# A change to a kernel

A Trainium2 kernel in raw Bass. Each change is traced through the code before it is run; then its result is given, and at the end why.

## The inputs

From the reference program:

~~~python
D_MODEL = 1024
BATCH = 1
SEQ = 256
DEPTH = 1
DEC_BATCH = 1
DEC_SEQ = 1024
PAST_LEN = 128
D_A = 1024
A_CHUNK = 128
A_GROUPS = 8
A_GROUP_DIM = D_A // A_GROUPS
D_B = 1024
B_HEAD_DIM = 128
B_HEADS = D_B // B_HEAD_DIM
B_CHUNK = 16
N_EXPERTS = 16
EXPERT_FF = 1024
CAPACITY_FACTOR = 2
EPS = 1e-6
SPLIT_SIZES = (D_A, D_A, D_B, D_B, D_B, D_B, D_B, D_MODEL, D_MODEL)
D_IN = 2 * D_A + 5 * D_B + 2 * D_MODEL
kernel_name = "hybrid_gmlp_hgrn2_ec_encoder"
_drawn_inputs = setup_inputs
def setup_inputs(seed: int = 0) -> dict:
    key = jax.random.key(seed)
    ks = jax.random.split(key, 20)
    f32 = jnp.float32
    def nrm(k, shape, scale):
        return jax.random.normal(k, shape, f32) * scale
    return {
        'x_prompt': nrm(ks[0], (BATCH, SEQ, D_MODEL), 1.0),
        'x_sample': nrm(ks[1], (DEC_BATCH, DEC_SEQ, D_MODEL), 1.0),
        'norm1_g': 1.0 + nrm(ks[2], (DEPTH, D_MODEL), 0.02),
        'w_in': nrm(ks[3], (DEPTH, D_MODEL, D_IN), D_MODEL ** -0.5),
        'a_vnorm_g': 1.0 + nrm(ks[4], (DEPTH, D_A), 0.02),
        'a_spatial_w': nrm(ks[5], (DEPTH, A_GROUPS, A_CHUNK, A_CHUNK), A_CHUNK ** -0.5),
        'a_spatial_b': 1.0 + nrm(ks[6], (DEPTH, A_GROUPS, A_CHUNK), 0.02),
        'b_lb_logits': 1.0 + nrm(ks[7], (2, DEPTH, D_B), 0.1),
        'b_onorm_g': 1.0 + nrm(ks[8], (DEPTH, B_HEAD_DIM), 0.02),
        'w_branch_a': nrm(ks[9], (DEPTH, D_A, D_MODEL), D_A ** -0.5),
        'w_branch_b': nrm(ks[10], (DEPTH, D_B, D_MODEL), D_B ** -0.5),
        'w_out': nrm(ks[11], (DEPTH, D_MODEL, D_MODEL), D_MODEL ** -0.5),
        'norm2_g': 1.0 + nrm(ks[12], (DEPTH, D_MODEL), 0.02),
        'w_router': nrm(ks[13], (DEPTH, D_MODEL, N_EXPERTS), D_MODEL ** -0.5),
        'w_exp_gate': nrm(ks[14], (DEPTH, N_EXPERTS, D_MODEL, EXPERT_FF), D_MODEL ** -0.5),
        'w_exp_up': nrm(ks[15], (DEPTH, N_EXPERTS, D_MODEL, EXPERT_FF), D_MODEL ** -0.5),
        'w_exp_down': nrm(ks[16], (DEPTH, N_EXPERTS, EXPERT_FF, D_MODEL), EXPERT_FF ** -0.5),
        'final_g': 1.0 + nrm(ks[17], (D_MODEL,), 0.02),
    }
def setup_inputs(seed=0):
    import zlib
    import numpy as np
    out = dict(_drawn_inputs(seed))
    spreads = {}
    factors = {'a_vnorm_g': 5.754,
     'a_spatial_b': 5.931,
     'b_onorm_g': 4.906,
     'norm2_g': 3.549,
     'final_g': 2.871}
    for name, (base, spread) in spreads.items():
        noise = np.random.default_rng([zlib.crc32(name.encode()), seed]).standard_normal(out[name].shape)
        drawn = base * np.exp(spread * noise) if base else spread * noise
        out[name] = __import__('jax').numpy.asarray(drawn.astype(out[name].dtype))
    for name, factor in factors.items():
        out[name] = (out[name] * factor).astype(out[name].dtype)
    return out
~~~

## The kernel

This version passes the check below. Parts that the changes do not touch are left out, as marked.

~~~python
import math
from contextlib import ExitStack, contextmanager
import concourse.bass as bass
from concourse import mybir
F32 = mybir.dt.float32
F32R = mybir.dt.float32r
U32 = mybir.dt.uint32
U8 = mybir.dt.uint8
ALU = mybir.AluOpType
ACT = mybir.ActivationFunctionType
AX = mybir.AxisListType
P = 128
D = 1024
# ... lines 14 to 17 left out
NT = T // P
NT_PROMPT = T_PROMPT // P
# ... lines 20 to 40 left out
class Stage:
# ... lines 42 to 68 left out
    def stand(self, eng):
        self.waited = self.waited or self.sem("waited")
        eng.sem_inc(self.waited, 1)
    @contextmanager
    def block(self):
        before, Stage.used = Stage.used, []
# ... lines 75 to 85 left out
class WeightStream:
    def __init__(self, st, per, first_tile=None, cuts=EVEN):
# ... lines 88 to 104 left out
        self.loaded = [st.sem(f"w_loaded{i}") for i in range(2)]
# ... lines 106 to 115 left out
    def load(self, sp, r, t, src):
# ... lines 117 to 120 left out
        sp.dma_start(self.raw[self.raw_slot[t]][:], src).then_inc(self.loaded[self.raw_slot[t]], 16)
    def split_hi(self, nc, act, r, t):
# ... lines 123 to 127 left out
        act.wait_ge(self.loaded[rs], 16 * turn)
# ... lines 129 to 149 left out
    def result(self, eng, r, t, part):
        g, c = self.parts * t + part, self.cuts[part]
        eng.wait_ge(self.group_done, self.parts * self.per * r + g + 1 + self.parts * CREDIT)
        return self.out[g % 2][:, 0:c.stop - c.start], self.bank_free[g % 2]
    def moved(self, eng, r, t):
        for b in range(2):
            eng.wait_ge(self.bank_free[b], self.parts * self.per // 2 * r + (self.parts * (t + 1) + 1 - b) // 2 + CREDIT)
# ... lines 157 to 164 left out
    def sp_credit(self, sp):
        if self.prepared:
            sp.sem_inc(self.loaded[0], 16)
def norm_in(nc, C, x_prompt, x_sample, norm1_g, b_lb_logits, b_onorm_g, a_vnorm_g, h_hi, h_lo, next_tile):
    PAIRS = NT // 2
    with Stage(nc, "n1") as st:
        x = st.sb("x", [P, NT, D])
        gain = st.sb("gain", [P, D])
        junk = st.sb("junk", [P, D])
        xn = st.sb("xn", [P, 2, D])
        ssq, var, std, rstd = (st.sb(n, [P, NT]) for n in ("ssq", "var", "std", "rstd"))
# ... lines 176 to 180 left out
        rstd_ready, xn_ready, xT_ready, hi_ready, lo_ready = (st.sem(n) for n in ("rstd_ready", "xn_ready", "xT_ready", "hi_ready", "lo_ready"))
        def load(sp):
            sp.dma_start(x[:, 0:2, :], x_prompt.rearrange("b (t p) d -> p (b t) d", p=P)).then_inc(x_loaded[0], 16)
            sp.dma_start(gain[:], norm1_g.broadcast_to([P, D])).then_inc(gain_loaded, 16)
# ... lines 185 to 189 left out
        with st.block() as block:
# ... lines 191 to 218 left out
            def _(dve):
                def scale(t):
                    dve.wait_ge(ssq_ready, t + 1)
                    nc.vector.tensor_scalar(var[:, t:t + 1], ssq[:, t:t + 1], 1.0 / D, EPS, ALU.mult,
                                            ALU.add).then_inc(var_ready, 1)
                    dve.wait_ge(std_ready, t + 1)
                    nc.vector.reciprocal(rstd[:, t:t + 1], std[:, t:t + 1]).then_inc(rstd_ready, 1)
                    dve.wait_ge(rstd_ready, t + 1)
                    if t >= 2:
                        dve.wait_ge(xT_ready, t - 1)
                    nc.vector.scalar_tensor_tensor(out=xn[:, t % 2, :], in0=x[:, t, :], scalar=rstd[:, t:t + 1],
                                                   in1=gain[:], op0=ALU.mult, op1=ALU.mult).then_inc(xn_ready, 1)
# ... lines 231 to 257 left out
def constants(nc, C, b_lb_logits, b_onorm_g, a_vnorm_g, load_ahead):
    with Stage(nc, "const") as s:
# ... lines 260 to 264 left out
        loaded, filled, half, made, lb_step = (s.sem(n) for n in ("loaded", "filled", "half", "made", "lb_step"))
        expo_ready = s.sem("expo_ready")
        with s.block() as block:
            @block.sync
            def _(sp):
                sp.dma_start(logits[:], b_lb_logits.rearrange("z a (h p) -> p (z a) h", p=P), allow_slow_non_contiguous=True).then_inc(loaded, 16)
                sp.dma_start(C.onorm[:], b_onorm_g.rearrange("a p -> p a"), allow_slow_non_contiguous=True).then_inc(loaded, 16)
                sp.dma_start(C.vnorm[:], a_vnorm_g.rearrange("a (g p) -> p (a g)", p=P), allow_slow_non_contiguous=True).then_inc(loaded, 16)
                load_ahead(sp)
                sp.wait_ge(loaded, 48)
# ... lines 275 to 294 left out
            def _(dve):
# ... lines 296 to 302 left out
                dve.wait_ge(loaded, 48)
# ... lines 304 to 309 left out
                nc.vector.tensor_tensor(prob[:], expo[:], top[:], ALU.mult).then_inc(lb_step, 1)
# ... lines 311 to 313 left out
                nc.vector.tensor_scalar(C.one_minus_lb[:], C.lb[:], -1.0, 1.0, ALU.mult, ALU.add)
# ... lines 315 to 325 left out
def hgrn2(nc, C, w_in, h_hi, h_lo, yb_dram, sg_dram, next_tiles):
    order = (COL_Q, COL_ZF, COL_ZB, COL_I, COL_GO)
    TQ, TZF, TZB, TI, TGO = range(5)
    with Stage(nc, "hg") as st:
# ... lines 330 to 332 left out
        q, vT, v, so, A, Kt_f, Kt_b = (st.sb(n, [P, T]) for n in ("q", "vT", "v", "so", "A", "Kt_f", "Kt_b"))
# ... lines 334 to 439 left out
        def dve_project(dve, r):
            every = [x[:].rearrange("p (n two) -> p n two", two=2) for x in (K_odd, K_even, K_rest)]
            odd, even, rest = every
            for z, (f, k, t) in enumerate(((f_f, odd, TZF), (f_b, even, TZB))):
# ... lines 444 to 446 left out
                nc.vector.tensor_scalar(f[:], f[:], om, lb, ALU.mult, ALU.add).then_inc(s["gates_ready"], 1)
                nc.vector.tensor_scalar(rest[:, :, 1 - z], k[:, :, 1 - z], om, None, ALU.mult).then_inc(s["gates_ready"], 1)
                if z:
                    dve.wait_ge(s["gates_ready"], 6 * r + 2)
                nc.vector.tensor_scalar(odd[:, :, z], k[:, :, z], om, None, ALU.mult).then_inc(s["gates_ready"], 1)
        def dve_output_gate(dve, r):
            W.moved(dve, r, TGO)
            nc.vector.tensor_tensor(so[:], go[:], so[:], ALU.mult).then_inc(s["silu_ready"], 1)
# ... lines 455 to 580 left out
        def k_level(eng, ops, g, j):
            eng.wait_ge(s["K_copied"], LEVELS * g + j)
            eng.wait_ge(s["K_ready"], LEVELS * g + j - 1 + 2 * LEVELS)
            if j > 1:
                eng.wait_ge(s["tot_ready"], 2 * (LEVELS * g + j - 1))
            else:
                eng.wait_ge(s["gla_step"], gla_at(g, DIAG))
            (old, n), (new, _), (rest, _) = quarters(K_at(j), j), quarters(K_at(j + 1), j), quarters(K_rest, j)
            for i in range(n):
# ... lines 590 to 592 left out
                op = ops.tensor_tensor(dst[:, :, i, :], old[:, :, i, :], over(total, 1 << (j - 1)), ALU.mult)
# ... lines 594 to 611 left out
        def dve_start(dve, g):
# ... lines 613 to 617 left out
            nc.vector.tensor_tensor(Q_f[:], q[:], f_f[:], ALU.mult).then_inc(s["Q_ready"], 1)
            nc.vector.tensor_tensor(Q_b[:], q[:], f_b[:], ALU.mult).then_inc(s["Q_ready"], 1)
            for l in range(1, LEVELS + 1):
                if l >= 2:
                    dve.wait_ge(s["tot_ready"], 2 * (LEVELS * g + l - 1))
                for F, tot in ((f_f, tot_f), (f_b, tot_b)):
                    two = level_total(F, tot, l)
                    nc.vector.tensor_tensor(total_of(F, tot, l), two[:, :, 0], two[:, :, 1], ALU.mult).then_inc(s["tot_ready"], 1)
# ... lines 626 to 635 left out
        def dve_level(dve, g, j):
# ... lines 637 to 639 left out
            for Q, F, tot, side in ((Q_f, f_f, tot_f, 1), (Q_b, f_b, tot_b, 0)):
                total = level_total(F, tot, j)
                half = pairs(Q[:], b)[:, :, side, :]
                nc.vector.tensor_tensor(half, half, over(total[:, :, 1 - side], b), ALU.mult).then_inc(s["Q_ready"], 1)
        def dve_states(dve, g):
# ... lines 645 to 649 left out
            for i in range(half):
                for n, c, to, S, tot, first in (runs[i], runs[i + half]):
# ... lines 652 to 656 left out
                    else:
                        nc.vector.scalar_tensor_tensor(out=S[:, to, :], in0=S[:, c, :], scalar=tot[:, c:c + 1],
                                                       in1=Gc[:, n, :], op0=ALU.mult, op1=ALU.add).then_inc(s["S_ready"], 1)
        def dve_output(dve, g):
            dve.wait_ge(s["silu_ready"], g + 1 + CREDIT)
            nc.vector.tensor_scalar(y[:], so[:], C.onorm[:], None, ALU.mult).then_inc(s["so_used"], 1)
# ... lines 663 to 666 left out
            nc.vector.tensor_tensor(y[:], y[:], rt[:], ALU.mult).then_inc(s["y_ready"], 1)
            dve.wait_ge(s["y_ready"], NY * g + 2 + CREDIT)
            y3 = y[:].rearrange("p (c t) -> p c t", t=P)
            nc.vector.tensor_tensor(y3, Gc[:, 0:NT, :], y3, ALU.mult).then_inc(s["y_ready"], 1)
# ... lines 671 to 743 left out
def gmlp(nc, C, w_in, w_s, b_s, h_hi, h_lo, ya_dram, next_tile):
    PER, ROUNDS = 2, GROUPS // 2
    with Stage(nc, "gm") as st:
# ... lines 747 to 756 left out
        var, std, rstd = (st.sb(n, [P, NT]) for n in ("var", "std", "rstd"))
        G = st.ps("G", [P, 6, 4, P])
        Gc = G[:].rearrange("p b c t -> p (b c) t")
        s = {n: st.sem(n) for n in ("v_turned", "v_copied", "v_squared", "v_summed", "var_ready", "std_ready",
                                    "rstd_ready", "vn_ready", "ws_turned", "wsT_ready", "mixed", "mix_scaled",
# ... lines 762 to 800 left out
        def pool_v_round(pool, r):
            for t in range(PER):
# ... lines 803 to 807 left out
                nc.gpsimd.tensor_tensor(sq[t][:], src, src, ALU.mult).then_inc(s["v_squared"], 1)
# ... lines 809 to 853 left out
        def dve_u_round(dve, i):
            for t in range(PER):
# ... lines 856 to 859 left out
                nc.vector.tensor_tensor(chunks(vn[t][:]), vg, over(rstd[:], P), ALU.mult).then_inc(s["vn_ready"], 1)
# ... lines 861 to 863 left out
                nc.vector.scalar_tensor_tensor(out=chunks(ya[t][:]), in0=out, scalar=C.vnorm[:, bass.ds(n, 1)],
                                               in1=bias[t][:].unsqueeze(1).broadcast_to([P, NT, P]),
                                               op0=ALU.mult, op1=ALU.add).then_inc(s["mix_scaled"], 1)
                W.moved(dve, ROUNDS + i, t)
                dve.wait_ge(s["mix_scaled"], n + 1 + CREDIT)
                nc.vector.tensor_tensor(ya[t][:], ya[t][:], act_out[t][:], ALU.mult).then_inc(s["ya_ready"], 1)
        with st.block() as block:
# ... lines 871 to 917 left out
            def _(dve):
# ... lines 919 to 923 left out
                nc.vector.tensor_reduce(var[:], ssq[:].rearrange("p g c -> p c g"), AX.X, ALU.add).then_inc(s["rstd_ready"], 1)
                dve.wait_ge(s["rstd_ready"], 1)
                nc.vector.tensor_scalar(var[:], var[:], 1.0 / D, EPS, ALU.mult, ALU.add).then_inc(s["var_ready"], 1)
                dve.wait_ge(s["std_ready"], 1)
                nc.vector.reciprocal(rstd[:], std[:]).then_inc(s["rstd_ready"], 1)
                dve.wait_ge(s["rstd_ready"], 2)
                with dve.Fori(0, ROUNDS) as i:
                    dve_u_round(dve, i)
class RowSplit:
    def __init__(self, st, src, ring, parts, hi, lo):
# ... lines 934 to 936 left out
        self.loaded = [st.sem(f"row_loaded{b}") for b in range(len(ring))]
        self.hi_ready, self.lo_even, self.lo_odd = (st.sem(n) for n in ("row_hi_ready", "row_lo_even", "row_lo_odd"))
    def load(self, sp):
        for i, (k, c) in enumerate(self.pieces):
# ... lines 941 to 945 left out
            sp.dma_start(self.ring[b], self.src[k * P:(k + 1) * P, c]).then_inc(self.loaded[b], 16)
    def split_hi(self, nc, act, i):
        k, c = self.pieces[i]
        b = i % len(self.ring)
        act.wait_ge(self.loaded[b], 16 * (i // len(self.ring) + 1))
        nc.scalar.activation(self.hi[:, k, c], self.ring[b], ACT.Copy).then_inc(self.hi_ready, 1)
    def split_lo(self, eng, ops, parity, done, start=0, stop=None):
        for i, (k, c) in enumerate(self.pieces):
            if i % 2 == parity and start <= i < (stop or len(self.pieces)):
                eng.wait_ge(self.hi_ready, i + 1)
                ops.tensor_tensor(self.lo[:, k, c], self.ring[i % len(self.ring)], self.hi[:, k, c].bitcast(F32),
                                  ALU.subtract).then_inc(done, 1)
    def ready(self, eng, n=None):
        n = n or len(self.pieces)
        eng.wait_ge(self.lo_even, (n + 1) // 2)
        if n > 1:
            eng.wait_ge(self.lo_odd, n // 2)
def merge(nc, C, name, w_in, col_gate, w_branch, y_dram, m_in, m_out, h_hi, h_lo, next_tile):
    PER = 2
    GATE, BRANCH = 0, 1
    with Stage(nc, name) as st:
# ... lines 967 to 997 left out
        def dve_round(dve, r):
# ... lines 999 to 1002 left out
            for part, c in enumerate(W.cuts):
                out, free = W.result(dve, r, BRANCH, part)
                nc.vector.tensor_tensor(m[:, c], out, sg[:, c], ALU.mult).then_inc(free, 1)
# ... lines 1006 to 1071 left out
def mix_route(nc, C, w_in, w_branch, w_out, y_dram, sg_dram, m_in, x_prompt, x_sample, norm2_g, w_router, x3, h2, w_first, h_hi, h_lo):
    ORDER = tuple(range(NT_PROMPT, NT)) + tuple(range(NT_PROMPT))
    NS = NT - NT_PROMPT
    HALF = D // 2
    WAVES_S, WAVES_P = CAP_S // 8, CAP_P // 8
    XR, HR = 4, 3
    GATES = KC - HG_GATES
    TILES, PARTS3 = GATES + KC, len(WIDE)
    KEPT = KC // 2
    EARLY = 5
    with Stage(nc, "mx") as st:
        raw1, hi1, lo1 = weight_buffers(st, 1)
        w_raw, w_hi, w_lo = ([f, n] for f, n in zip(C.first_tile, (raw1, hi1, lo1)))
        m = st.sb("m", [P, KC, T])
        ya_hi = st.sb("ya_hi", [P, KEPT, T], F32R)
        ya_lo_at = st.next_address()
        ya_lo = st.sb("ya_lo", [P, KEPT, T], F32R)
        staging = st.sb("staging", [P, 3 * D])
        m_prev = st.sb("m_prev", [P, 2, T])
        def flat(t):
            return t[:].rearrange("p a b -> p (a b)")
        def piece(ap, at, *shape):
            n = math.prod(shape)
            own = ap[:, at:at + n]
            return own if len(shape) == 1 else own.rearrange("p (a b) -> p a b", b=shape[1])
        own_lo, own_m_prev = flat(h_lo), flat(m_prev)
        late_hi, late_lo = flat(ya_hi), flat(ya_lo)
        def y_hi(k):
            return ya_hi[:, k, :] if k < KEPT else h_hi[:, k - KEPT, :]
        def y_lo(k):
            return ya_lo[:, k, :] if k < KEPT else h_hi[:, k, :]
        def o_hi(k):
            return piece(own_lo, k * D, D) if k < EARLY else piece(late_hi, (k - EARLY) * D, D)
        def o_lo(k):
            if k < EARLY:
                return piece(own_lo, (EARLY + k) * D, D)
            return piece(late_hi, (KC - EARLY + k - EARLY) * D, D) if k < KC - 1 else piece(late_lo, 0, D)
        y_raw = [m[:, 2, :], m[:, 3, :], staging[:, 0:T], staging[:, T:2 * T]]
        o_raw = [staging[:, i * D:(i + 1) * D] for i in range(3)]
        m_hi, m_lo, hT = [w_hi[i % 2] for i in range(2)], [w_lo[i % 2] for i in range(2)], w_raw
        x = [st.over(f"x{i}", [P, D], ya_lo_at + 4 * (1 + i) * D)[:] for i in range(XR)]
        first_raw = [r[:] for r in C.raw]
        h = [st.over(f"h{i}", [P, D], C.h_at + 4 * (KC + i) * D)[:] for i in range(2)] + [piece(own_m_prev, 0, D)]
        gain = piece(staging, 0, D)
        at = [D]
        def small(*shape):
            n = math.prod(shape)
            at[0] += n
            return piece(staging, at[0] - n, *shape)
        spare = own_m_prev[:, D:2 * D]
        wr, partial, pick = piece(spare, 0, KC, TILE), piece(spare, 2 * P, P), piece(spare, 3 * P, NE)
        flip_part = piece(spare, 4 * P, P)
        ssq, var, std, rstd, top, total, inv = (piece(spare, 5 * P + i * NT, NT) for i in range(7))
        wins_mask = st.sb("wins_mask", [P, NE], U8)
        prob_s = piece(own_m_prev, 2 * D, HALF_S // P, 2 * NE).rearrange("p t (h e) -> p t h e", h=2)
        shifted, expo, prob_p = small(NT, NE), small(NT, NE), small(NT_PROMPT, NE)
        aff_p, aff_s = small(T_PROMPT)[0:NE], small(HALF_S)[0:2 * NE]
        val_s, val_p = small(CAP_S)[0:2 * NE], small(CAP_P)[0:NE]
        idx_s, idx_p = small(CAP_S)[0:2 * NE].bitcast(U32), small(CAP_P)[0:NE].bitcast(U32)
        idxf_s, idxf_p = small(CAP_S)[0:2 * NE], small(CAP_P)[0:NE]
        first, second = small(2, NE), small(2, NE)
        flip = small(P)
        wins, best = (piece(own_m_prev, 2 * D + P + i * NE, NE) for i in range(2))
        assert at[0] <= 3 * D
        o = [[st.ps(f"o{b}{a}", [P, HALF]) for a in range(2)] for b in range(2)]
        turned = st.ps("turned", [P, KC, P])
        logit_bank, aff_bank = st.ps("logit_bank", [P, 512]), st.ps("aff_bank", [P, 512])
        logits = logit_bank[:, 0:NT * NE].rearrange("p (t e) -> p t e", e=NE)
        quads = logit_bank[:, 256:256 + P]
        affT_p, affT_s = aff_bank[0:NE, 0:T_PROMPT], aff_bank[0:2 * NE, :]
        halves = turned[:].rearrange("p (a k) c -> p a (k c)", a=2)
        proj = [logit_bank[:], aff_bank[:], halves[:, 0, :], halves[:, 1, :]]
        s = {n: st.sem(n) for n in (
            "t_hi_ready", "t_lo_ready", "y_hi_ready", "y_lo_ready", "y_late_hi", "y_late_lo", "sg_loaded", "group_done", "gate_moved", "branch_moved", "added",
            "loaded", "w_hi_ready", "w_lo_ready", "m_hi_ready", "m_lo_ready", "wo_done", "x2_ready",
            "ssq_ready", "var_ready", "std_ready", "rstd_ready", "h_ready", "h_turned", "hT_ready", "quads_ready", "partial_ready", "logits_ready", "wr_cleared", "pick_ready",
            "top_ready", "shifted_ready", "exp_ready", "total_ready", "inv_ready", "prob_ready", "aff_turned", "aff_ready",
            "max_found", "index_found", "replaced", "listed", "listed_p", "list_turned", "flip_half", "flip_ready", "merge_step", "flipped",
            "raw_loaded", "col_ready", "cur_copied", "first_gathered")}
        x3_stored = [st.sem(f"x3_stored{i}") for i in range(XR)]
        h_stored = [st.sem(f"h_stored{i}") for i in range(HR)]
        t_loaded = [st.sem(f"t_loaded{i}") for i in range(2)]
        y_loaded = [st.sem(f"y_loaded{i}") for i in range(KEPT)]
        w_loaded = [st.sem(f"w_loaded{i}") for i in range(3)]
        prev_loaded = [st.sem(f"prev_loaded{i}") for i in range(2)]
        x_loaded = [st.sem(f"x_loaded{i}") for i in range(XR)]
        ALL_GATES, ALL_GROUPS = GATES * PARTS3, TILES * PARTS3
        def rows(pair, t):
            a, n = (pair[0], t) if t < NT_PROMPT else (pair[1], t - NT_PROMPT)
            return a[n * P:(n + 1) * P, :]
        def sp_tile(sp, n):
            if n > 2:
                sp.wait_ge(s["t_hi_ready"], n - 2)
                sp.wait_ge(s["t_lo_ready"], n - 2)
            src = cols(w_in, COL_GB + (HG_GATES + n) * P) if n < GATES else cols(w_branch, (n - GATES) * P)
            sp.dma_start(w_raw[n % 2][:], src).then_inc(t_loaded[n % 2], 16)
        def sp_y(sp, k):
            if k >= KEPT:
                sp.wait_ge(s["y_hi_ready"], k - KEPT + 1)
                sp.wait_ge(s["y_lo_ready"], k - KEPT + 1)
            sp.dma_start(y_raw[k % KEPT], y_dram[k * P:(k + 1) * P, :]).then_inc(y_loaded[k % KEPT], 16)
        def sp_sg(sp, r):
            if r >= 2:
                sp.wait_ge(s["y_late_hi"], PARTS3 * KEPT)
                sp.wait_ge(s["y_late_lo"], PARTS3 * KEPT)
            sp.dma_start(m[:, r, :], sg_dram[r * P:(r + 1) * P, :]).then_inc(s["sg_loaded"], 16)
        def sp_prev(sp, r):
            if r >= 2:
                sp.wait_ge(s["added"], PARTS3 * (r - 1))
            sp.dma_start(m_prev[:, r % 2, :], m_in[r * P:(r + 1) * P, :]).then_inc(prev_loaded[r % 2], 16)
        def sp_w(sp, k):
            if k >= 3:
                sp.wait_ge(s["w_lo_ready"], k - 2)
            else:
                sp.wait_ge(s["y_late_hi"], PARTS3 * KEPT)
                sp.wait_ge(s["y_late_lo"], PARTS3 * KEPT)
            sp.dma_start(o_raw[k % 3], w_out[k * P:(k + 1) * P, :]).then_inc(w_loaded[k % 3], 16)
        def sp_x(sp, i):
            if i >= XR:
                sp.wait_ge(x3_stored[i % XR], 16 * (i // XR))
                sp.wait_ge(s["h_ready"], i - XR + 1)
            else:
                sp.wait_ge(s["group_done"], ALL_GROUPS)
            sp.dma_start(x[i % XR], rows((x_prompt[0], x_sample[0]), ORDER[i])).then_inc(x_loaded[i % XR], 16)
        def sp_store(sp, i):
            sp.wait_ge(s["x2_ready"], i + 1)
            sp.dma_start(rows(x3, ORDER[i]), x[i % XR]).then_inc(x3_stored[i % XR], 16)
            sp.wait_ge(s["h_ready"], i + 1)
            sp.dma_start(rows(h2, ORDER[i]), h[i % HR]).then_inc(h_stored[i % HR], 16)
        def act_tile(act, n):
            if n >= TILES:
                return
            if n >= 2:
                act.wait_ge(s["group_done"], PARTS3 * (n - 1))
            act.wait_ge(t_loaded[n % 2], 16 * (n // 2 + n % 2))
            nc.scalar.activation(w_hi[n % 2][:], w_raw[n % 2][:], ACT.Copy).then_inc(s["t_hi_ready"], 1)
        def pool_tile(pool, n):
            pool.wait_ge(s["t_hi_ready"], n)
            nc.gpsimd.tensor_tensor(w_lo[n % 2][:], w_raw[n % 2][:], w_hi[n % 2][:].bitcast(F32), ALU.subtract).then_inc(s["t_lo_ready"], 1)
        def act_y(act, k):
            act.wait_ge(y_loaded[k], 16)
            nc.scalar.activation(y_hi(k), y_raw[k], ACT.Copy).then_inc(s["y_hi_ready"], 1)
        def dve_y(dve, k):
            dve.wait_ge(s["y_hi_ready"], k + 1)
            nc.vector.tensor_tensor(y_lo(k), y_raw[k], y_hi(k).bitcast(F32), ALU.subtract).then_inc(s["y_lo_ready"], 1)
        def act_y_late(act, part, k):
            if part == 0:
                act.wait_ge(s["group_done"], ALL_GATES)
                act.wait_ge(y_loaded[k % KEPT], 32)
            c = WIDE[part]
            nc.scalar.activation(y_hi(k)[:, c], y_raw[k % KEPT][:, c], ACT.Copy).then_inc(s["y_late_hi"], 1)
        def dve_y_late(dve, part, k):
            dve.wait_ge(s["y_late_hi"], KEPT * part + k - KEPT + 1)
            c = WIDE[part]
# ... lines 1226 to 1230 left out
        def dve_mix(dve, r, part):
# ... lines 1232 to 1240 left out
            nc.vector.tensor_tensor(m[:, r, c], proj[g % 4][:, 0:c.stop - c.start], m[:, r, c], ALU.mult).then_inc(s["branch_moved"], 1)
# ... lines 1242 to 1256 left out
        def mixed(eng, i):
            end = (ORDER[i] + 1) * P
            part = next(n for n, c in enumerate(WIDE) if end <= c.stop)
            eng.wait_ge(s["added"], PARTS3 * (KC - 1) + part + 1)
# ... lines 1261 to 1303 left out
                        mm = nc.tensor.matmul(o[b][a][:], t[b][:, k, :], w(k)[:, a * HALF:(a + 1) * HALF],
                                              start=(k == 0 and n == 0), stop=(k == KC - 1 and n == 2))
                if k == KC - 1:
                    mm.then_inc(s["wo_done"], 1)
                if k in between:
                    between[k]()
        def pe_turn(pe, i):
            pe.wait_ge(s["h_ready"], i + 1)
            if i:
                pe.wait_ge(s["hT_ready"], i)
            for k in range(KC):
                mm = nc.tensor.transpose(turned[:, k, :], h[i % HR][:, k * P:(k + 1) * P], C.ident[:])
            mm.then_inc(s["h_turned"], 1)
        def pe_quads(pe, i):
            pe.wait_ge(s["hT_ready"], i + 1)
            if i == 0:
                pe.wait_ge(s["loaded"], 32)
            else:
                pe.wait_ge(s["partial_ready"], i)
            if i >= NS:
                pe.wait_ge(s["shifted_ready"], 1)
            for k in range(KC):
                j = k % 4
                mm = nc.tensor.matmul(quads[j * TILE:(j + 1) * TILE, :], wr[:, k, :], hT[i % 2][:, k, :], start=(k < 4), stop=(k >= 4))
            mm.then_inc(s["quads_ready"], 1)
        def pe_logits(pe, i):
            pe.wait_ge(s["partial_ready"], i + 1)
            if i == 0:
                pe.wait_ge(s["pick_ready"], 1)
            nc.tensor.matmul(logits[:, i, :], partial[:], pick[:], start=True, stop=True).then_inc(s["logits_ready"], 1)
        def pe_aff_s(pe):
            pe.wait_ge(s["prob_ready"], 1)
            for t in range(HALF_S // P):
                mm = nc.tensor.transpose(affT_s[:, t * P:(t + 1) * P], prob_s[:, t].rearrange("p h e -> p (h e)"), C.ident[:])
            mm.then_inc(s["aff_turned"], 1)
        def pe_aff_p(pe):
            pe.wait_ge(s["prob_ready"], 2)
            pe.wait_ge(s["aff_ready"], 1)
            for t in range(NT_PROMPT):
                mm = nc.tensor.transpose(affT_p[:, t * P:(t + 1) * P], prob_p[:, t, :], C.ident[:])
            mm.then_inc(s["aff_turned"], 1)
        def act_norm(act, i):
            act.wait_ge(s["x2_ready"], i + 1)
            if i >= HR:
                act.wait_ge(h_stored[i % HR], 16 * (i // HR))
                act.wait_ge(s["h_turned"], i - HR + 1)
            nc.scalar.activation(h[i % HR], x[i % XR][:], ACT.Square, accum_out=ssq[:, i:i + 1]).then_inc(s["ssq_ready"], 1)
            act.wait_ge(s["var_ready"], i + 1)
            nc.scalar.activation(std[:, i:i + 1], var[:, i:i + 1], ACT.Sqrt).then_inc(s["std_ready"], 1)
        def act_turned(act, i):
            act.wait_ge(s["h_turned"], i + 1)
            if i >= 2:
                act.wait_ge(s["quads_ready"], i - 1)
            nc.scalar.activation(hT[i % 2][:], turned[:], ACT.Copy).then_inc(s["hT_ready"], 1)
        def act_partial(act, i):
            act.wait_ge(s["quads_ready"], i + 1)
            if i:
                act.wait_ge(s["logits_ready"], i)
            nc.scalar.activation(partial[:], quads, ACT.Copy).then_inc(s["partial_ready"], 1)
        def act_exp(act, n, ts):
            act.wait_ge(s["shifted_ready"], n + 1)
            nc.scalar.activation(expo[:, ts, :], shifted[:, ts, :], ACT.Exp).then_inc(s["exp_ready"], 1)
        def dve_add(dve, i):
            dve.wait_ge(s["wo_done"], i + 1)
            dve.wait_ge(x_loaded[i % XR], 16 * (i // XR + 1))
            for a in range(2):
                c = slice(a * HALF, (a + 1) * HALF)
                tt = nc.vector.tensor_tensor(x[i % XR][:, c], o[i % 2][a][:], x[i % XR][:, c], ALU.add)
            tt.then_inc(s["x2_ready"], 1)
        def dve_norm(dve, i):
            c = slice(i, i + 1)
            dve.wait_ge(s["ssq_ready"], i + 1)
# ... lines 1376 to 1381 stand in the diff
                dve.wait_ge(h_stored[i % HR], 16 * (i // HR))
                dve.wait_ge(s["h_turned"], i - HR + 1)
# ... lines 1384 to 1389 stand in the diff
                return a[:, ts].unsqueeze(2).broadcast_to([P, count, NE])
            dve.wait_ge(s["logits_ready"], last)
            nc.vector.tensor_reduce(top[:, ts], logits[:, ts, :], AX.X, ALU.max).then_inc(s["top_ready"], 1)
            dve.wait_ge(s["top_ready"], n + 1)
            nc.vector.tensor_tensor(shifted[:, ts, :], logits[:, ts, :], wide(top), ALU.subtract).then_inc(s["shifted_ready"], 1)
            dve.wait_ge(s["exp_ready"], n + 1)
            nc.vector.tensor_reduce(total[:, ts], expo[:, ts, :], AX.X, ALU.add).then_inc(s["total_ready"], 1)
            dve.wait_ge(s["total_ready"], n + 1)
            nc.vector.reciprocal(inv[:, ts], total[:, ts]).then_inc(s["inv_ready"], 1)
            dve.wait_ge(s["inv_ready"], n + 1)
            if n == 0:
                nc.vector.tensor_tensor(prob_s[:].rearrange("p t h e -> p h t e"), expo[:, ts, :].rearrange("p (h t) e -> p h t e", h=2),
                                        inv[:, ts].rearrange("p (h t) -> p h t", h=2).unsqueeze(3).broadcast_to([P, 2, HALF_S // P, NE]),
                                        ALU.mult).then_inc(s["prob_ready"], 1)
            else:
                nc.vector.tensor_tensor(prob_p[:], expo[:, ts, :], wide(inv), ALU.mult).then_inc(s["prob_ready"], 1)
        def wave(dve, work, val, idx, w, done):
            c = slice(8 * w, 8 * w + 8)
            if done + w:
                dve.wait_ge(s["replaced"], done + w)
            nc.vector.max(val[:, c], work).then_inc(s["max_found"], 1)
            dve.wait_ge(s["max_found"], done + w + 1)
            nc.vector.max_index(idx[:, c], val[:, c], work).then_inc(s["index_found"], 1)
            dve.wait_ge(s["index_found"], done + w + 1)
            nc.vector.match_replace(work, val[:, c], work, -1.0).then_inc(s["replaced"], 1)
        flipped = turned[:, 0, 0:2 * NE]
        def merge_halves(dve):
            for n, add in enumerate((0.0, float(HALF_S))):
                dve.wait_ge(s["list_turned"], n + 1)
                nc.vector.tensor_copy(first[:, n, :], o[0][n][:, 0:NE]).then_inc(s["merge_step"], 1)
                nc.vector.tensor_scalar(second[:, n, :], o[0][n][:, NE:2 * NE], add, None, ALU.add).then_inc(s["merge_step"], 1)
            dve.wait_ge(s["flipped"], 1)
            dve.wait_ge(s["merge_step"], 4)
            nc.vector.tensor_tensor(wins[:], first[:, 0, :], flipped[:, 0:NE], ALU.is_ge).then_inc(s["merge_step"], 1)
            nc.vector.tensor_tensor(C.gate_s[:], first[:, 0, :], flipped[:, 0:NE], ALU.max)
            nc.vector.tensor_copy(best[:], flipped[:, NE:2 * NE]).then_inc(s["merge_step"], 1)
            dve.wait_ge(s["merge_step"], 5)
            nc.vector.tensor_copy(wins_mask[:], wins[:]).then_inc(s["merge_step"], 1)
            dve.wait_ge(s["merge_step"], 7)
            nc.vector.copy_predicated(best[:], wins_mask[:], first[:, 1, :]).then_inc(s["merge_step"], 1)
            dve.wait_ge(s["merge_step"], 8)
            nc.vector.tensor_copy(C.col_s[:], best[:]).then_inc(s["col_ready"], 1)
        C.first_gathered = s["first_gathered"]
        def pool_first_rows(pool):
            pool.wait_ge(s["wo_done"], NT)
            pool.wait_ge(s["col_ready"], 1)
            nc.gpsimd.tensor_copy(C.cur[:], C.col_s[:, 0:1]).then_inc(s["cur_copied"], 1)
            pool.wait_ge(s["cur_copied"], 1)
            for i in range(NS - HR, NS):
                pool.wait_ge(h_stored[i % HR], 16 * (i // HR + 1))
            nc.gpsimd.indirect_dma_start(C.x_s[:], None, h2[1], bass.IndirectOffsetOnAxis(ap=C.cur[:], axis=0)).then_inc(C.first_gathered, 16)
        with st.block() as block:
            @block.sync
            def _(sp):
                sp_tile(sp, 1)
                for k in range(KEPT):
                    sp_y(sp, k)
                sp_tile(sp, 2)
                sp_sg(sp, 0)
                sp_sg(sp, 1)
                sp_prev(sp, 0)
                sp_prev(sp, 1)
                sp_tile(sp, 3)
                for k in range(KEPT, KC):
                    sp_y(sp, k)
                for n in range(4, GATES + 2):
                    sp_tile(sp, n)
                for r in range(2, HG_GATES):
                    sp_sg(sp, r)
                for k in range(3):
                    sp_w(sp, k)
                for r in range(2, KC):
                    sp_tile(sp, GATES + r)
                    sp_prev(sp, r)
                    if r + 1 < KC:
                        sp_w(sp, r + 1)
                for i in range(3):
                    sp_x(sp, i)
                sp.wait_ge(s["wr_cleared"], 1)
                sp.dma_start(wr[:, :, 0:NE], w_router.rearrange("(k p) e -> p k e", p=P)).then_inc(s["loaded"], 16)
                sp.wait_ge(s["w_lo_ready"], KC)
                sp.dma_start(gain, norm2_g.broadcast_to([P, D])).then_inc(s["loaded"], 16)
                for i in range(NT):
                    if i + XR - 1 < NT:
                        sp_x(sp, i + XR - 1)
                    if i == 1:
                        for r, src in zip(first_raw, w_first):
                            sp.dma_start(r, src).then_inc(s["raw_loaded"], 16)
                    sp_store(sp, i)
                for i in range(NT - XR, NT):
                    sp.wait_ge(x3_stored[i % XR], 16 * (i // XR + 1))
                for i in range(NT - HR, NT):
                    sp.wait_ge(h_stored[i % HR], 16 * (i // HR + 1))
                sp.wait_ge(s["raw_loaded"], 16 * len(first_raw))
            @block.scalar
            def _(act):
                act_tile(act, 1)
                for n in range(GATES):
                    if n == 0:
                        act_y(act, 0)
                        act_y(act, 1)
                    for part in range(PARTS3):
                        act_gate(act, n, part)
                        if n == 0 and part < 2:
                            act_y(act, 2 + part)
                    act_tile(act, n + 2)
                for part in range(PARTS3):
                    for k in range(KEPT, KC):
                        act_y_late(act, part, k)
                for r in range(KC):
                    if r < EARLY:
                        act_w(act, r)
                    if r == KC - 1:
                        act_m(act, 0)
                    act_tile(act, GATES + r + 2)
                for k in range(EARLY, KC):
                    act_w(act, k)
                act_m(act, 1)
                for i in range(NT):
                    act_norm(act, i)
                    act_m(act, i + 2)
                    act_turned(act, i)
                    act_partial(act, i)
                    if i == NS - 1:
                        act_exp(act, 0, slice(0, NS))
                act_exp(act, 1, slice(NS, NT))
            @block.gpsimd
            def _(pool):
                for n in range(1, TILES):
                    pool_tile(pool, n)
                pool.wait_ge(s["added"], PARTS3 * KC)
                nc.gpsimd.memset(wr[:], 0.0).then_inc(s["wr_cleared"], 1)
                pool.wait_ge(s["wo_done"], 1)
                nc.gpsimd.affine_select(out=flip_part[:], in_=C.ones[:], compare_op=ALU.is_ge, fill=0.0, base=1 - CAP_S,
                                        pattern=[[1, P]], channel_multiplier=1).then_inc(s["flip_half"], 1)
# ... lines 1525 to 1530 stand in the diff
                for n in range(TILES):
                    pe_tile(pe, n)
                for i in range(NT):
                    between = {}
                    if i == NS:
                        between = {3: lambda: pe_turn(pe, NS - 1), 5: lambda: pe_quads(pe, NS - 1), 6: lambda: pe_logits(pe, NS - 1)}
                    elif i:
                        between = {4: lambda: pe_turn(pe, i - 1), 6: lambda: pe_quads(pe, i - 1), KC - 1: lambda: pe_logits(pe, i - 1)}
                    if i == NS + 1:
                        between[0] = lambda: pe_aff_s(pe)
                    pe_wo(pe, i, between)
                pe_turn(pe, NT - 1)
                pe_quads(pe, NT - 1)
                pe_logits(pe, NT - 1)
                pe.wait_ge(s["listed"], 1)
                nc.tensor.transpose(o[0][0][:, 0:2 * NE], val_s[:], C.ident[0:2 * NE, 0:2 * NE]).then_inc(s["list_turned"], 1)
                nc.tensor.transpose(o[0][1][:, 0:2 * NE], idxf_s[:], C.ident[0:2 * NE, 0:2 * NE]).then_inc(s["list_turned"], 1)
                pe.wait_ge(s["flip_ready"], 1)
                pe.wait_ge(s["merge_step"], 4)
                nc.tensor.matmul(flipped, flip[:], second[:].rearrange("p a e -> p (a e)"), start=True, stop=True).then_inc(s["flipped"], 1)
                pe_aff_p(pe)
                pe.wait_ge(s["listed_p"], 1)
                nc.tensor.transpose(o[1][0][0:CAP_P, 0:NE], idxf_p[:], C.ident[0:NE, 0:NE]).then_inc(s["list_turned"], 1)
                for j in range(P // CAP_P):
                    mm = nc.tensor.matmul(o[1][1][j * CAP_P:(j + 1) * CAP_P, 0:NE], val_p[:], C.ident[0:NE, 0:NE], start=True, stop=True)
                mm.then_inc(s["list_turned"], 1)
            @block.vector
            def _(dve):
                for k in range(KEPT):
                    dve_y(dve, k)
                for part in range(PARTS3):
                    for k in range(KEPT, KC):
                        dve_y_late(dve, part, k)
                for r in range(KC):
                    for part in range(PARTS3):
                        dve_mix(dve, r, part)
                        if r == KC - 1 and part == 1:
                            dve_m(dve, 0)
                    if r < EARLY:
                        dve_w(dve, r)
                nc.vector.tensor_reduce(pick[:], C.ident[:].rearrange("p (j e) -> p e j", j=4)[:, 0:NE, :],
                                        AX.X, ALU.add).then_inc(s["pick_ready"], 1)
                for k in range(EARLY, KC):
                    dve_w(dve, k)
                for i in range(NS):
                    dve_m(dve, i + 1)
                    dve_add(dve, i)
                    dve_norm(dve, i)
                dve_m(dve, NS + 1)
                dve_softmax(dve, 0, slice(0, NS), NS)
                dve_add(dve, NS)
                dve.wait_ge(s["aff_turned"], 1)
                nc.vector.tensor_copy(aff_s[:], affT_s).then_inc(s["aff_ready"], 1)
                dve.wait_ge(s["aff_ready"], 1)
                for w in range(WAVES_S):
                    wave(dve, aff_s[:], val_s, idx_s, w, 0)
                    if w == 1:
                        dve_norm(dve, NS)
                    if w == 6:
                        dve_add(dve, NS + 1)
                    if w == 8:
                        dve_norm(dve, NS + 1)
                dve.wait_ge(s["index_found"], WAVES_S)
                nc.vector.tensor_copy(idxf_s[:], idx_s[:]).then_inc(s["listed"], 1)
                merge_halves(dve)
                dve_softmax(dve, 1, slice(NS, NT), NT)
                dve.wait_ge(s["aff_turned"], 2)
                nc.vector.tensor_copy(aff_p[:], affT_p).then_inc(s["aff_ready"], 1)
                dve.wait_ge(s["aff_ready"], 2)
                for w in range(WAVES_P):
                    wave(dve, aff_p[:], val_p, idx_p, w, WAVES_S)
# ... lines 1602 to 1609 left out
def experts(nc, C, h2, x3, w_g, w_u, w_d, final_g, y_prompt, y_sample):
# ... lines 1611 to 1615 left out
    RAW, RING, BANKS = 6, 8, 3
# ... lines 1617 to 1622 left out
    with Stage(nc, "ex") as st:
# ... lines 1624 to 1647 left out
        s = {n: st.sem(n) for n in (
            "cur_ready", "gathered_s",
            "gathered_p", "x_turned", "x_p_turned", "x_hi_ready", "x_lo_ready", "x_p_ready", "w_hi_ready", "w_lo_ready", "unit_done", "prompt_done",
            "gated", "gated_p", "h_made", "h_p_made", "h_turned", "h_p_turned", "h_hi_ready", "h_lo_ready", "h_p_ready", "y_s_moved", "y_p_moved", "out_ready",
            "added_s", "added_p")}
        loaded = [st.sem(f"loaded{p}") for p in range(RAW)]
# ... lines 1654 to 1657 left out
        f_ssq, f_var, f_std, f_rstd = (st.sb(f"f_{n}", [P, NT + 3]) for n in ("ssq", "var", "std", "rstd"))
        f = {n: st.sem(f"f_{n}") for n in ("gain_loaded", "ssq_ready", "var_ready", "std_ready", "rstd_ready", "y_ready", "y_stored",
# ... lines 1660 to 1687 left out
        def dve_variance(dve, n, rows=P):
            dve.wait_ge(f["ssq_ready"], n + 1)
            nc.vector.tensor_scalar(f_var[0:rows, n:n + 1], f_ssq[0:rows, n:n + 1], 1.0 / D, EPS, ALU.mult, ALU.add).then_inc(f["var_ready"], 1)
        def dve_scale(dve, n, data, rows=P, done=None):
            c = slice(n, n + 1)
            dve.wait_ge(f["std_ready"], n + 1)
            nc.vector.reciprocal(f_rstd[0:rows, c], f_std[0:rows, c]).then_inc(f["rstd_ready"], 1)
            if n == 0:
                dve.wait_ge(f["gain_loaded"], 16)
            dve.wait_ge(f["rstd_ready"], n + 1)
            nc.vector.scalar_tensor_tensor(out=data, in0=data, scalar=f_rstd[0:rows, c], in1=fin_gain[0:rows, :],
                                           op0=ALU.mult, op1=ALU.mult).then_inc(done or f["y_ready"], 1)
# ... lines 1700 to 1730 left out
        def dve_last_s(dve, d):
# ... lines 1732 to 1735 left out
            nc.vector.scalar_tensor_tensor(out=fin_s[:, c], in0=out[(D0 + d) % BANKS][:], scalar=gate_s[:, NE - 1:NE], in1=last_x_s[:, c],
                                           op0=ALU.mult, op1=ALU.add).then_inc(f["sum_s"], 1)
        def sp_load(sp, q):
# ... lines 1739 to 1746 left out
            sp.dma_start(raw[q % RAW][:], w[e, r:r + D // 2, :].rearrange("(k p) n -> p k n", p=P)).then_inc(loaded[q % RAW], 16)
# ... lines 1748 to 1753 left out
        def split_hi(act, u):
# ... lines 1755 to 1759 left out
            if e or r >= PRE:
                act.wait_ge(loaded[r], 16 * (e + (r >= PRE)))
            nc.scalar.activation(w_hi[u % RING][:], src, ACT.Copy).then_inc(s["w_hi_ready"], 1)
        def split_lo(eng, ops, u):
# ... lines 1764 to 1766 left out
            eng.wait_ge(s["w_hi_ready"], u + 1)
            ops.tensor_tensor(w_lo[u % RING][:], src, w_hi[u % RING][:].bitcast(F32), ALU.subtract).then_inc(s["w_lo_ready"], 1)
# ... lines 1769 to 1791 left out
        def sample_done(eng, q):
            eng.wait_ge(s["unit_done"], UNITS * (q + 1))
# ... lines 1794 to 1804 left out
        def dve_h(dve, e, half):
# ... lines 1806 to 1808 left out
            if n:
                dve.wait_ge(s["h_turned"], n)
            nc.vector.tensor_tensor(h[:], out[q % BANKS][:], gs[:, half, :], ALU.mult).then_inc(s["h_made"], 1)
        def dve_h_p(dve, e):
# ... lines 1813 to 1816 left out
            nc.vector.tensor_tensor(h_p[:], out_p2, gs_p[:], ALU.mult).then_inc(s["h_p_made"], 1)
        def act_h(act, e, half):
            n = 2 * e + half
            act.wait_ge(s["h_turned"], n + 1)
# ... lines 1821 to 1915 left out
        def sample_rows(e):
            return (s["gathered_s"], 16 * e) if e else (C.first_gathered, 16)
# ... lines 1918 to 1939 left out
        def pe_turn_h(pe, e, half, first):
# ... lines 1941 to 1945 left out
            mm.then_inc(s["h_turned"], 1)
# ... lines 1947 to 1952 left out
        def pe_turn_x(pe, e, first):
            if first:
                pe.wait_ge(C.first_gathered, 16)
# ... lines 1956 to 2124 left out
~~~

## The check

Each version is built for the chip and then run in the instruction-level simulator with its race detector on. The run must end, and the outputs must be finite and agree with the reference within bounds. A version can fail by a data race, a semaphore race, a deadlock, NaN or inf, wrong values, a read of memory that it has not written, or a refusal by the build. The simulator fills memory that was never written with NaN and refuses most reads of bytes that still belong to an earlier tile.

## Change 1, to the kernel above

~~~diff
--- before.py
+++ after.py
@@ -1376,14 +1376,17 @@
             nc.vector.tensor_scalar(var[:, c], ssq[:, c], 1.0 / D, EPS, ALU.mult, ALU.add).then_inc(s["var_ready"], 1)
             dve.wait_ge(s["std_ready"], i + 1)
             nc.vector.reciprocal(rstd[:, c], std[:, c]).then_inc(s["rstd_ready"], 1)
+            if i < NS:
+                scale_rows(dve, nc.vector, i)
+        def scale_rows(eng, ops, i):
             if i == 0:
-                dve.wait_ge(s["loaded"], 32)
+                eng.wait_ge(s["loaded"], 32)
             if i >= HR:
-                dve.wait_ge(h_stored[i % HR], 16 * (i // HR))
-                dve.wait_ge(s["h_turned"], i - HR + 1)
-            dve.wait_ge(s["rstd_ready"], i + 1)
-            nc.vector.scalar_tensor_tensor(out=h[i % HR][:], in0=x[i % XR][:], scalar=rstd[:, c], in1=gain[:],
-                                           op0=ALU.mult, op1=ALU.mult).then_inc(s["h_ready"], 1)
+                eng.wait_ge(h_stored[i % HR], 16 * (i // HR))
+                eng.wait_ge(s["h_turned"], i - HR + 1)
+            eng.wait_ge(s["rstd_ready"], i + 1)
+            ops.scalar_tensor_tensor(out=h[i % HR][:], in0=x[i % XR][:], scalar=rstd[:, i:i + 1], in1=gain[:],
+                                     op0=ALU.mult, op1=ALU.mult).then_inc(s["h_ready"], 1)
         def dve_softmax(dve, n, ts, last):
             count = ts.stop - ts.start
             def wide(a):
@@ -1525,6 +1528,8 @@
                 pool.wait_ge(s["flip_half"], 1)
                 nc.gpsimd.affine_select(out=flip[:], in_=flip_part[:], compare_op=ALU.is_ge, fill=0.0, base=CAP_S - 1,
                                         pattern=[[-1, P]], channel_multiplier=-1).then_inc(s["flip_ready"], 1)
+                for i in range(NS, NT):
+                    scale_rows(pool, nc.gpsimd, i)
                 pool_first_rows(pool)
             @block.tensor
             def _(pe):
~~~

### Trace

1. The diff, hunk by hunk.
 - In `dve_norm`, the multiply that writes `h[i % HR]` leaves the function body and is called through `scale_rows(dve, nc.vector, i)` only for `i < NS`.
 - `scale_rows(eng, ops, i)` holds the waits on `loaded`, `h_stored[i % HR]`, `h_turned` and `rstd_ready`, the reads of `x[i % XR]`, `rstd[:, i:i + 1]` and `gain`, the write of `h[i % HR]`, and the increment of `h_ready`.
 - The gpsimd block calls `scale_rows(pool, nc.gpsimd, i)` for `i` in `range(NS, NT)`, after `flip_ready` and before `pool_first_rows`.

2. Numbers. SEQ 256 gives NT_PROMPT = 2 and DEC_SEQ 1024 gives eight sample tiles, so NT = 10 and NS = 8. HR = 3 and XR = 4. Pool takes i = 8 (`h[2]`, `x[0]`) and i = 9 (`h[0]`, `x[1]`). Vector keeps i = 0..7. All ten increments of `h_ready` still exist, one per tile.

3. Is the index right after `c` becomes `i:i + 1`? `c = slice(i, i + 1)` in `dve_norm` is the same column. For i = 0 it is 0:1, for i = 4 it is 4:5, and for i = 9 it is 9:10, inside NT = 10. `scale_rows` is a sibling function defined before the engine blocks run, so the name resolves on both calls.

4. Are Vector's trips unchanged? i = 0 waits `loaded` 32, then `rstd_ready` 1. i = 4 waits `h_stored[1]` 16, `h_turned` 2, `rstd_ready` 5. i = 7 waits `h_stored[1]` 32, `h_turned` 5, `rstd_ready` 8. These are the former values.

5. Pool's trips. i = 8 waits `h_stored[2]` 32 (stores of tiles 2 and 5), `h_turned` 6 (transpose of tile 5, the last reader of `h[2]`) and `rstd_ready` 9. i = 9 waits `h_stored[0]` 48 (tiles 0, 3, 6), `h_turned` 7 (tile 6) and `rstd_ready` 10. The old readers of each slot are covered by Pool's own waits.

6. Can `act_norm`'s write of its squares into the same `h` slot collide with Pool's write? `act_norm(act, 8)` writes `h[2]` and increments `ssq_ready` to 9. Vector waits on that and increments `var_ready`; Scalar waits on that and increments `std_ready`. Vector waits on that before its reciprocal brings `rstd_ready` to 9, and Pool waits for 9. The chain orders the square before Pool's write, and the same holds with 10 for tile 9.

7. Does Pool read finished `x`? `dve_add(dve, 8)` writes both halves of `x[0]`, with `x2_ready` 9 on the second. The Vector queue is strict FIFO by the Trainium skill's page on the tensor engine, and the first half precedes the second there. `act_norm` waits on 9, and the chain of step 6 carries on to Pool. For tile 9, `dve_add(dve, NS + 1)` at w = 6 precedes `dve_norm` at w = 8. SP's store of `x` only reads it. No `sp_x` follows tile 9, so neither slot is reloaded.

8. Pool never waits on `loaded`. Could `gain` be stale? Vector's i = 0 trip waits `loaded` 32, the total of both 16-unit DMAs, before every later reciprocal. `rstd_ready` 9 therefore comes after the gain landed. `gain` sits at `staging[0:D]`, while `small` starts at D, so Vector's later writes to `aff_s`, `val_s`, `first` and `second` miss it. `rstd` is in `spare`, from 5P + 3*NT, clear of `h[2]` at 0:D and of `top`, `total` and `inv`.

9. `h_ready` now has two incrementers. Could Pool's increment for tile 8 arrive before Vector's for tile 7, letting `pe_turn(pe, 7)` or `sp_store` pass early? `act_turned(act, 7)` waits `h_turned` 8, and `pe_turn(pe, 7)` waited for `h_ready` 8. Scalar reaches `act_norm(act, 8)` only after that, and `std_ready` 9 is its product. Pool needs `rstd_ready` 9, so `h_ready` is already 8 when Pool adds the ninth. The tenth comes from the same Pool stream. No wait on `h_ready` can be met by a wrong increment.

10. Does the move open a cycle? Pool waits for tile 8 with `flip_ready` already issued. Vector reaches `dve_norm(dve, 8)` at w = 1 after `dve_add(dve, 8)`; `aff_turned` 1 comes at `between[0]` of `pe_wo(pe, 9)`. Scalar's square of tile 8 needs only x2 and old slots. Pool then gives `h_ready` 9, PE turns tile 8 at k = 4 of tile 9, Scalar makes `hT`, and PE finishes `wo_done` 10. Vector at w = 6 adds tile 9; at w = 8 it makes `rstd_ready` 10. Pool makes `h_ready` 10, for which `pe_turn(pe, NT - 1)` stands. None of these steps waits on `first_gathered` or on `col_ready`.

11. Does `pool_first_rows` suffer from its later place? It waits `wo_done` 10 and `col_ready` 1. Vector increments `col_ready` in `merge_halves`, after all `WAVES_S` waves. That needs `flipped`, which PE issues after its last turn, quads and logits for tile 9. These need `h_ready` 10, made by Pool just before it enters `pool_first_rows`. The chain ends. Its waits on `h_stored` are 32, 48 and 48 for tiles 5, 6 and 7, and stay satisfied when tile 8 or 9 adds 16.

12. What did Vector's program order protect before? With the two multiplies gone, Vector proceeds sooner into `wave` and later into `merge_halves`. Its writes in `wave` and `merge_halves` themselves go to `work`, `val`, `idx`, `first`, `second`, `wins`, `wins_mask`, `best`, `C.gate_s` and `C.col_s`; none is `x[0]`, `x[1]`, `h[0]`, `h[2]`, `gain` or `rstd`. `wins` and `best` start at 2D + P of `own_m_prev`, beyond `h[2]`. The consumers of h, PE and SP, wait on `h_ready`, and SP waits for the last h stores before its block ends.

13. Is the operand set legal on Pool? `h`, `x`, `rstd` and `gain` are all SBUF float32, so the ban on PSUM does not bite. Each core handles its own sixteen partitions, and the preceding Pool instruction writes only `flip`, which the multiply does not read. The Trainium skill does not say whether `scalar_tensor_tensor` with a per-partition scalar is accepted on GpSimd; the printed Pool code uses `tensor_tensor`, `memset`, `tensor_copy` and `affine_select`. This is a residual doubt about the build, with no printed line showing a refusal.

14. Weighing. The arithmetic is unchanged: the same two multiplies in fp32. The riskiest new access is Pool's write of `h[2]` for tile 8, together with the shared `h_ready`. It is closed by `eng.wait_ge(s["rstd_ready"], i + 1)` through Scalar's `act_turned(act, 7)`. No cycle, race or unwritten read emerges. The expectation is a pass, with a refusal by the build as the main remaining risk.

Verdict before the run: it passes the check (chance of passing: 73 in 100).

### Result

The version was refused by the build.

~~~text
ValueError: I-12198: Engine Pool is invalid for TensorScalarPtr instruction. Must be DVE. A scalar_tensor_tensor runs only on the Vector engine (DVE), and the compiler refuses the program. Use nc.vector.scalar_tensor_tensor
  line 2104, in build: mix_route(nc, C, w_in, I["w_branch_b"][0], I["w_out"][0], yb, sg, m_a, I["x_prompt"], I["x_sample"],
  line 1519, in mix_route: @block.gpsimd
  line 1532, in _: scale_rows(pool, nc.gpsimd, i)
  line 1388, in scale_rows: ops.scalar_tensor_tensor(out=h[i % HR][:], in0=x[i % XR][:], scalar=rstd[:, i:i + 1], in1=gain[:],
~~~

## Trying a fix

I-12198 refuses a `scalar_tensor_tensor` on Pool. The innermost frame, line 1388, is `ops.scalar_tensor_tensor` in `scale_rows`, reached from the added line 1532, `scale_rows(pool, nc.gpsimd, i)`. The loop over `range(NS, NT)` gives `i` = 8 first, so Pool's first call is refused. Step 13 raised this doubt without settling it.

A repair has to do the tile on Pool with a form Pool accepts. The printed Pool code uses `tensor_tensor`, so `x` times the broadcast `rstd` column goes into `h`, and `h` times `gain` follows. The second needs a wait on the first, and only it may raise `h_ready`. `flip_half` can count the first product: its printed wait for 1 stands earlier on Pool. Moving the multiply back to Vector would undo the change. No other printed Pool call has this form.

~~~diff
--- before.py
+++ after.py
@@ -1386,6 +1386,11 @@
                 eng.wait_ge(s["h_turned"], i - HR + 1)
             eng.wait_ge(s["rstd_ready"], i + 1)
-            ops.scalar_tensor_tensor(out=h[i % HR][:], in0=x[i % XR][:], scalar=rstd[:, i:i + 1], in1=gain[:],
-                                     op0=ALU.mult, op1=ALU.mult).then_inc(s["h_ready"], 1)
+            if i < NS:
+                ops.scalar_tensor_tensor(out=h[i % HR][:], in0=x[i % XR][:], scalar=rstd[:, i:i + 1], in1=gain[:],
+                                         op0=ALU.mult, op1=ALU.mult).then_inc(s["h_ready"], 1)
+            else:
+                ops.tensor_tensor(h[i % HR][:], x[i % XR][:], rstd[:, i:i + 1].broadcast_to([P, D]), ALU.mult).then_inc(s["flip_half"], 1)
+                eng.wait_ge(s["flip_half"], i - NS + 2)
+                ops.tensor_tensor(h[i % HR][:], h[i % HR][:], gain[:], ALU.mult).then_inc(s["h_ready"], 1)
         def dve_softmax(dve, n, ts, last):
             count = ts.stop - ts.start
~~~

Pool now issues only `tensor_tensor`, with the products in the former order. `flip_half` counts 1 for the flip, 2 for tile 8 and 3 for tile 9, so the waits are 2 and 3; each new increment follows the earlier wait for 1. `h_ready` still rises once per tile, after the second product. The remaining risks are the broadcast column on Pool and a hidden ordering fault in the move, which the refusal kept from being simulated. A pass is likely. Chance of passing: 85 in 100.

The patched version passed the check.

The run confirms that Pool accepts both `tensor_tensor` forms, broadcast column included, and that the checked order holds; it was not run on a chip. The patch cures the fault and keeps tiles 8 and 9 on Pool, giving up the fused multiply there. "Pool now issues only `tensor_tensor`" holds for those two tiles; the Pool block also has `memset`, `affine_select` and `tensor_copy`.

## Why change 1 failed

The rule comes from the build's message: a `scalar_tensor_tensor` runs only on the Vector engine. The message names the engine, not the operands' memory or dtype. Before the change `dve_norm` named the engine outright, `nc.vector.scalar_tensor_tensor`, for every tile, so no other engine could be handed the instruction. The calls of `scale_rows` with `nc.vector` stay legal.

The trace in hindsight. The verdict, and step 14's expectation of a pass, were wrong. Step 13 asked the right question and listed Pool instructions printed in the kernel, but left the doubt as residual. That no printed line showed a refusal is no evidence that the build accepts the instruction.

The printed code held a hint: every `scalar_tensor_tensor` shown before the change is issued through `nc.vector`, while functions such as `split_lo` and `k_level` that take `ops` use `ops.tensor_tensor`. That pattern raises the risk but proves nothing. Knowledge of the build's engine rule was needed to settle it.

Steps 5 to 12 on ordering were not tested by the refusal, since no program was built. The patched version keeps the same three Pool waits on `h_stored`, `h_turned` and `rstd_ready`, and it passed the check.

To carry over. When a change passes another engine's namespace into a helper, check each instruction in the helper for that engine, not only its operands; `scalar_tensor_tensor` is refused on Pool, while the patched version uses two `tensor_tensor` instructions there.
